# Scratch columns behind the split register waits, and the order of SP's group and weight loads in the PEER tail

A Trainium2 kernel in raw Bass, reviewed for correctness before it was run.

## The reference

~~~python
import math
import jax, jax.numpy as jnp
from jax import lax
import numpy as np
D_MODEL = 2048
BATCH = 1
SEQ = 512
DEPTH = 1
CHUNK = 64
Q_BLOCK = 128
HEAD_DIM = 128
N_FOX_HEADS = 8
N_SB_HEADS = 8
D_FOX = N_FOX_HEADS * HEAD_DIM
D_SB = N_SB_HEADS * HEAD_DIM
D_MIX = D_FOX + D_SB
D_IN = 4 * D_FOX + 3 * D_SB + N_FOX_HEADS
N_KEYS = 128
N_EXPERTS = N_KEYS * N_KEYS
PEER_HEADS = 8
PEER_TOPK = 16
PEER_DKEY = 256
PEER_HALF = PEER_DKEY // 2
PEER_TOK_BLOCK = 128
EPS = 1e-6
kernel_name = "fox_stickbreak_peer_hybrid_block"
def rmsnorm(x, g):
    xf = x.astype(jnp.float32)
    r = lax.rsqrt(jnp.mean(xf * xf, axis=-1, keepdims=True) + EPS)
    return (xf * r).astype(x.dtype) * g
def fox_block(q_blk, k_ctx, v_ctx, c_q, c_k, t0):
    logits = jnp.einsum('bhqd,bhkd->bhqk', q_blk, k_ctx,
                        preferred_element_type=jnp.float32) * (HEAD_DIM ** -0.5)
    logits = logits + c_q[..., :, None] - c_k[..., None, :]
    tq = t0 + jnp.arange(q_blk.shape[2])
    tk = jnp.arange(k_ctx.shape[2])
    mask = tk[None, :] <= tq[:, None]
    logits = jnp.where(mask, logits, -jnp.inf)
    p = jax.nn.softmax(logits, axis=-1)
    return jnp.einsum('bhqk,bhkd->bhqd', p.astype(v_ctx.dtype), v_ctx)
def stick_breaking_block(q_blk, k_ctx, v_ctx, t0):
    z = jnp.einsum('bhqd,bhkd->bhqk', q_blk, k_ctx,
                   preferred_element_type=jnp.float32) * (HEAD_DIM ** -0.5)
    tq = t0 + jnp.arange(q_blk.shape[2])
    tk = jnp.arange(k_ctx.shape[2])
    mask = tk[None, :] < tq[:, None]
    log_beta = jax.nn.log_sigmoid(z)
    log_1mb = jnp.where(mask, jax.nn.log_sigmoid(-z), 0.0)
    suffix = lax.cumsum(log_1mb, axis=3, reverse=True) - log_1mb
    a = jnp.where(mask, jnp.exp(log_beta + suffix), 0.0)
    return jnp.einsum('bhqk,bhkd->bhqd', a.astype(v_ctx.dtype), v_ctx)
def hybrid_mixer(xn, w_in, b_forget, q_norm_g, k_norm_g, w_out):
    B, S, _ = xn.shape
    proj = xn @ w_in
    def heads(t, n_heads):
        return t.reshape(B, S, n_heads, HEAD_DIM).transpose(0, 2, 1, 3)
    o = 0
    q_f = rmsnorm(heads(proj[..., o:o + D_FOX], N_FOX_HEADS), q_norm_g); o += D_FOX
    k_f = rmsnorm(heads(proj[..., o:o + D_FOX], N_FOX_HEADS), k_norm_g); o += D_FOX
    v_f = heads(proj[..., o:o + D_FOX], N_FOX_HEADS); o += D_FOX
    gate_f = jax.nn.sigmoid(proj[..., o:o + D_FOX]); o += D_FOX
    q_s = heads(proj[..., o:o + D_SB], N_SB_HEADS); o += D_SB
    k_s = heads(proj[..., o:o + D_SB], N_SB_HEADS); o += D_SB
    v_s = heads(proj[..., o:o + D_SB], N_SB_HEADS); o += D_SB
    f_logit = proj[..., o:o + N_FOX_HEADS].astype(jnp.float32) + b_forget
    log_f = jax.nn.log_sigmoid(f_logit)
    c = jnp.cumsum(log_f, axis=1).transpose(0, 2, 1)
    fox_out, sb_out = [], []
    for i in range(S // Q_BLOCK):
        t0 = i * Q_BLOCK
        end = t0 + Q_BLOCK
        fox_out.append(fox_block(q_f[:, :, t0:end], k_f[:, :, :end], v_f[:, :, :end],
                                 c[:, :, t0:end], c[:, :, :end], t0))
        sb_out.append(stick_breaking_block(q_s[:, :, t0:end], k_s[:, :, :end],
                                           v_s[:, :, :end], t0))
    fox = jnp.concatenate(fox_out, axis=2).transpose(0, 2, 1, 3).reshape(B, S, D_FOX)
    sb = jnp.concatenate(sb_out, axis=2).transpose(0, 2, 1, 3).reshape(B, S, D_SB)
    mixed = jnp.concatenate([fox * gate_f, sb], axis=-1)
    return mixed @ w_out
def peer_ffn(xn, w_pq, sub_keys, u, v):
    B, S, D = xn.shape
    T = B * S
    xt = xn.reshape(T, D)
    q = (xt @ w_pq).reshape(T, PEER_HEADS, 2, PEER_HALF)
    s = jnp.einsum('thcd,hcnd->thcn', q, sub_keys,
                   preferred_element_type=jnp.float32)
    s1, i1 = lax.top_k(s[:, :, 0], PEER_TOPK)
    s2, i2 = lax.top_k(s[:, :, 1], PEER_TOPK)
    cand = (s1[..., :, None] + s2[..., None, :]).reshape(T, PEER_HEADS, PEER_TOPK * PEER_TOPK)
    cidx = (i1[..., :, None] * N_KEYS + i2[..., None, :]).reshape(T, PEER_HEADS, PEER_TOPK * PEER_TOPK)
    top_s, pos = lax.top_k(cand, PEER_TOPK)
    idx = jnp.take_along_axis(cidx, pos, axis=-1)
    g = jax.nn.softmax(top_s, axis=-1).astype(xn.dtype)
    n_blk = T // PEER_TOK_BLOCK
    E = PEER_HEADS * PEER_TOPK
    def block(args):
        xb, ib, gb = args
        ub = u[ib]
        h = jax.nn.gelu(jnp.einsum('ted,td->te', ub, xb), approximate=False)
        vb = v[ib]
        return jnp.einsum('te,ted->td', gb * h, vb)
    out = lax.map(block, (xt.reshape(n_blk, PEER_TOK_BLOCK, D),
                          idx.reshape(n_blk, PEER_TOK_BLOCK, E),
                          g.reshape(n_blk, PEER_TOK_BLOCK, E)))
    return out.reshape(B, S, D)
def setup_inputs(seed: int = 0) -> dict:
    key = jax.random.key(seed)
    ks = jax.random.split(key, 14)
    f32 = jnp.float32
    nrm = lambda k, shape, scale: jax.random.normal(k, shape, f32) * scale
    return {
        "x": jax.random.normal(ks[0], (BATCH, SEQ, D_MODEL), f32),
        "attn_norm_g": 1.0 + nrm(ks[1], (DEPTH, D_MODEL), 0.02),
        "w_in": nrm(ks[2], (DEPTH, D_MODEL, D_IN), D_MODEL ** -0.5),
        "b_forget": 3.0 + nrm(ks[3], (DEPTH, N_FOX_HEADS), 0.5),
        "q_norm_g": 1.0 + nrm(ks[4], (DEPTH, HEAD_DIM), 0.02),
        "k_norm_g": 1.0 + nrm(ks[5], (DEPTH, HEAD_DIM), 0.02),
        "w_out": nrm(ks[6], (DEPTH, D_MIX, D_MODEL), D_MIX ** -0.5),
        "ffn_norm_g": 1.0 + nrm(ks[7], (DEPTH, D_MODEL), 0.02),
        "w_peer_q": nrm(ks[8], (DEPTH, D_MODEL, PEER_HEADS * PEER_DKEY), D_MODEL ** -0.5),
        "peer_sub_keys": nrm(ks[9], (DEPTH, PEER_HEADS, 2, N_KEYS, PEER_HALF), PEER_HALF ** -0.5),
        "peer_u": nrm(ks[10], (DEPTH, N_EXPERTS, D_MODEL), D_MODEL ** -0.5),
        "peer_v": nrm(ks[11], (DEPTH, N_EXPERTS, D_MODEL), PEER_HEADS ** -0.5),
    }
def reference(x, attn_norm_g, w_in, b_forget, q_norm_g, k_norm_g, w_out,
              ffn_norm_g, w_peer_q, peer_sub_keys, peer_u, peer_v):
    h = x
    for l in range(DEPTH):
        xn = rmsnorm(h, attn_norm_g[l])
        h = h + hybrid_mixer(xn, w_in[l], b_forget[l], q_norm_g[l], k_norm_g[l], w_out[l])
        hn = rmsnorm(h, ffn_norm_g[l])
        h = h + peer_ffn(hn, w_peer_q[l], peer_sub_keys[l], peer_u[l], peer_v[l])
    return h
_drawn_inputs = setup_inputs
def setup_inputs(seed=0):
    import zlib
    import numpy as np
    out = dict(_drawn_inputs(seed))
    spreads = {}
    factors = {'q_norm_g': 7.606, 'k_norm_g': 6.608}
    for name, (base, spread) in spreads.items():
        noise = np.random.default_rng([zlib.crc32(name.encode()), seed]).standard_normal(out[name].shape)
        drawn = base * np.exp(spread * noise) if base else spread * noise
        out[name] = __import__('jax').numpy.asarray(drawn.astype(out[name].dtype))
    for name, factor in factors.items():
        out[name] = (out[name] * factor).astype(out[name].dtype)
    return out
~~~

## The kernel before

This version failed with a data race:

~~~text
RaceCondition: Single-core race (core 0)
WRITE(carry) without proper synchronization with prior op WRITE(carry) which is Pool instruction #253, but this WRITE is only synchronized with Pool instructions through #251.
Prior Instruction I-1021 :  PL TensorTensor wait:S[slotT_done]>=R[Pool_tmp_1018] out=[dt.float32@carry_set:[[2, 128], [1, 1]]] in=[dt.float32@ones_set:[[128, 128], [1, 1]], dt.float32@ones_set:[[128, 128], [1, 1]]] op=AluOpType.mult 
Current Instruction I-1027 :  PL TensorTensor wait:S[gate_done]>=R[Pool_tmp_1024] out=[dt.float32@carry_set:[[2, 128], [1, 1]]] in=[dt.float32@ones_set:[[128, 128], [1, 1]], dt.float32@ones_set:[[128, 128], [1, 1]]] op=AluOpType.mult 
~~~

Parts that the change does not touch are left out, as marked.

~~~python
from contextlib import ExitStack
import concourse.bass as bass
from concourse import mybir
F32 = mybir.dt.float32
F32R = mybir.dt.float32r
BF16 = mybir.dt.bfloat16
U32 = mybir.dt.uint32
ALU = mybir.AluOpType
ACT = mybir.ActivationFunctionType
AX = mybir.AxisListType
P = 128
T = 512
D = 2048
TB = T // P
KC = D // P
HD = 128
NFOX = 8
NSB = 8
HEADS = NFOX + NSB
PH = 8
TOPK = 16
NKEYS = 128
GRP = 4
NGRP = NKEYS // GRP
CH = D // 512
LAG = 8
GT = 32
NGC = T // GT
EPS = 1e-6
SCALE = float(HD) ** -0.5
LOWEST = -3.0e38
MASKED = -1.0e30
N_FOX = 1
N_SB = N_FOX + 4 * NFOX
N_OUT = N_SB + 3 * NSB
N_PQ = N_OUT + CH * (HEADS // 4)
N_PRO = N_PQ + 2 * PH
N_MAIN = N_PRO + GRP * LAG
N_TAIL = N_MAIN + 2 * GRP * (NGRP - LAG)
N_END = N_TAIL + GRP * LAG
M_PQ = N_OUT
M_PRO = M_PQ + 2 * PH
M_MAIN = M_PRO + GRP * LAG
TOPK_STEPS = 23
FOX_OFF = [P * i * (i + 1) // 2 for i in range(TB + 1)]
COL_OFF = [0]
for _j in range(TB):
    COL_OFF.append(COL_OFF[-1] + P * (TB - _j))
TRI = FOX_OFF[TB]
def build(nc, x, attn_g, w_in, b_forget, q_g, k_g, w_out, ffn_g, w_pq, sub_keys, u, v, out):
    ctx = ExitStack()
    with ctx:
        def sb(name, shape, dt=F32):
            return ctx.enter_context(nc.sbuf_tensor(name, shape, dt))
        def sem(name):
            return ctx.enter_context(nc.semaphore(name))
        score_dram = nc.dram_tensor("score_scratch", [TB, P, 2 * PH * NKEYS], F32, kind="Internal").ap()
        gate_dram = nc.dram_tensor("gate_scratch", [NGC, P, NKEYS * GT], F32, kind="Internal").ap()
        act_dram = nc.dram_tensor("act_scratch", [NKEYS, P, T], F32, kind="Internal").ap()
        acc = sb("acc", [P, TB, D])
        mixed = acc[:].rearrange("p a b -> p (a b)")
        xh = sb("xh", [P, KC, T], F32R)
        xl = sb("xl", [P, KC, T], F32R)
        raw = [sb(f"raw{s}", [P, D]) for s in range(2)]
        wh = [sb(f"wh{s}", [P, D], F32R) for s in range(2)]
        wl = [sb(f"wl{s}", [P, D], F32R) for s in range(2)]
        gh = sb("gh", [P, GRP * T], F32R)
        gl = sb("gl", [P, GRP * T], F32R)
        gate_hi = sb("gate_hi", [P, P], F32R)
        ident = sb("ident", [P, P])
        ones = sb("ones", [P, P])
        neg_ones = sb("neg_ones", [P, P])
        neg_tri = sb("neg_tri", [P, P])
        strict = sb("strict", [P, P])
        iota128 = sb("iota128", [P, P])
        iota16 = sb("iota16", [P, TOPK])
        ident_b = sb("ident_b", [P, P], BF16)
        fox_mask = sb("fox_mask", [P, P], BF16)
        sb_mask = sb("sb_mask", [P, P], BF16)
        gains = sb("gains", [P, 2, KC])
        qk_gain = sb("qk_gain", [P, 3])
        bf = sb("bf", [PH, 1])
        eps = sb("eps", [P, 1])
        stat = sb("stat", [P, 16])
        fox_stat = sb("fox_stat", [P, 16])
        carry = sb("carry", [P, 2])
        arena = sb("arena", [P, 10700])
        def at(o, n, parts=P):
            return arena[0:parts, o:o + n]
        rows = [at(0, D), at(D, D)]
        scaled = [at(2 * D, 512), at(2 * D + 512, 512)]
        q_raw, k_raw, q_sq, k_sq, qn, kn, vT, gT, vtok = (at(512 * i, 512) for i in range(9))
        prob = at(4608, TRI)
        probT = at(4608 + TRI, TRI)
        sp_ = at(4608 + 2 * TRI, TRI)
        o_ = 4608 + 3 * TRI
        cl = at(o_, 512, 64)
        cr = at(o_ + 512, 512, 64)
        csum = at(o_ + 1024, 512, PH)
        ftmp = at(4608, 512, PH)
        flog = at(4608 + 512, 512, PH)
        sel = ident[0:PH, 0:PH]
        keysT = at(0, 2 * PH * NKEYS).rearrange("p (j n) -> p j n", n=NKEYS)
        qp = [at(2048, 512), at(2560, 512)]
        s_out = [at(3072, 512), at(3584, 512)]
        gate_piece = at(0, NKEYS * GT)
        s_cur = at(4096, 2048)
        o_ = 6144
        top_v = at(o_, 256).rearrange("p (h c k) -> p h c k", h=PH, c=2)
        top_i = at(o_ + 256, 256).bitcast(U32).rearrange("p (h c k) -> p h c k", h=PH, c=2)
        top_if = at(o_ + 512, 256)
        best = at(o_ + 768, 128)
        pos = at(o_ + 896, 128).bitcast(U32)
        pos2 = at(o_ + 1024, 256).bitcast(U32)
        pos2f = at(o_ + 1280, 256)
        slots = at(o_ + 1536, 384).rearrange("p (a b) -> p a b", a=3)
        slotT = at(o_ + 1920, 384).rearrange("p (a b) -> p a b", a=3)
        gate_lo = at(o_ + 2304, 128)
        gsum = at(o_ + 2432, 16)
        weight = at(o_ + 2448, 128)
        h_out = [at(9216, 512), at(9728, 512)]
        h_grp = at(4096, GRP * T)
        g_grp = at(6144, GRP * T)
        banks = [ctx.enter_context(nc.psum_tensor(f"bank{b}", [P, 512], F32)) for b in range(8)]
        gemm_bank = [banks[4], banks[5]]
        CHUNK_BANKS = [[banks[6], banks[7], banks[4], banks[5]], banks[0:4]]
        score_dram_j = score_dram.rearrange("b p (j n) -> j p b n", n=NKEYS)
        gate_groups = gate_dram.rearrange("c p (g n) -> g p c n", n=GRP * GT)
        act_groups = act_dram.rearrange("(g e) p t -> g p e t", e=GRP)
        x_loaded = sem("x_loaded")
        const_loaded = sem("const_loaded")
        const_base = sem("const_base")
        const_ready = sem("const_ready")
        raw_loaded = [sem(f"raw_loaded{s}") for s in range(2)]
        hi_done = sem("hi_done")
        lo_done = sem("lo_done")
        unit_done = sem("unit_done")
        freed = [sem(f"gemm_freed{s}") for s in range(2)]
        sumsq_done = sem("sumsq_done")
        root_done = sem("root_done")
        inv_done = sem("inv_done")
        row_scaled = sem("row_scaled")
        turned = sem("turned")
        gained = sem("gained")
        xh_done = sem("xh_done")
        xl_done = sem("xl_done")
        act_step = sem("act_step")
        dve_step = sem("dve_step")
        csum_done = sem("csum_done")
        sq_done = sem("sq_done")
        ss_done = sem("ss_done")
        rms_done = sem("rms_done")
        rinv_done = sem("rinv_done")
        qk_normed = sem("qk_normed")
        c_ready = sem("c_ready")
        logits_done = sem("logits_done")
        nmax_done = sem("nmax_done")
        exp_done = sem("exp_done")
        rsum_inv = sem("rsum_inv")
        prob_done = sem("prob_done")
        vt_done = sem("vt_done")
        vtok_done = sem("vtok_done")
        pt_done = sem("pt_done")
        pt_out = sem("pt_out")
        o_done = sem("o_done")
        gate_step = sem("gate_step")
        mixed_done = sem("mixed_done")
        zt_done = sem("zt_done")
        abs_done = sem("abs_done")
        ln_step = sem("ln_step")
        sp_done = sem("sp_done")
        tri_done = sem("tri_done")
        at_done = sem("at_done")
        chunk_done = sem("chunk_done")
        chunk_out = sem("chunk_out")
        keys_loaded = sem("keys_loaded")
# ... lines 177 to 195 left out
        w_hi = sem("w_hi")
        w_lo = sem("w_lo")
        y_stored = sem("y_stored")
        mix_hi = sem("mix_hi")
# ... lines 200 to 214 left out
        def split_lo(pool, k, i=0, stride=0):
            s = k % 2
            pool.wait_ge(hi_done, k + 1 + stride * i)
            nc.gpsimd.tensor_tensor(wl[s][:], raw[s][:], wh[s][:].bitcast(F32),
                                    ALU.subtract).then_inc(lo_done, 1)
        def gemm(pe, k, m, i=0, stride=0, mstride=0):
# ... lines 221 to 241 left out
                    begin = first and e == 0
                    end = final and e == GRP - 1
                    if begin:
                        prev(tb)
                    nc.tensor.matmul(bank[:], a_hi(e)[:, rows_], w_h[:, e], start=begin, stop=False)
                    nc.tensor.matmul(bank[:], a_hi(e)[:, rows_], w_l[:, e], start=False, stop=False)
                    mm = nc.tensor.matmul(bank[:], a_lo(e)[:, rows_], w_h[:, e], start=False, stop=end)
                    if end and tb < TB - 1:
                        mm.then_inc(chunk_done, 1)
            mm.then_inc(unit_done, 1)
        def add_chunk(dve, k, cc, c, odd, i=0, stride=0, cstride=0):
            for tb in range(TB):
                if tb < TB - 1:
                    dve.wait_ge(chunk_done, (TB - 1) * cc + tb + 1 + (TB - 1) * cstride * i)
                else:
                    dve.wait_ge(unit_done, k + 1 + stride * i)
                dst = acc[:, tb, c * 512:(c + 1) * 512] if isinstance(c, int) else \
                    acc[:, tb, bass.ds(c * 512, 512)]
                nc.vector.tensor_tensor(dst, CHUNK_BANKS[odd][tb][:], dst, ALU.add).then_inc(chunk_out, 1)
        def norm_act(act, z):
            for tb in range(TB):
                r = TB * z + tb
                if tb >= 2:
                    act.wait_ge(turned, 16 * z + 4 * (tb - 1))
                nc.scalar.activation(rows[tb % 2], acc[:, tb, :], ACT.Square,
                                     accum_out=stat[:, tb:tb + 1]).then_inc(sumsq_done, 1)
                act.wait_ge(sumsq_done, r + 1)
                nc.scalar.activation(stat[:, 4 + tb:5 + tb], stat[:, tb:tb + 1], ACT.Sqrt,
                                     bias=eps[:, 0:1], scale=1.0 / D).then_inc(root_done, 1)
                if tb:
                    norm_hi(act, z, tb - 1)
            norm_hi(act, z, TB - 1)
        def norm_hi(act, z, tb):
            for a in range(4):
                g = 16 * z + 4 * tb + a
                act.wait_ge(gained, g + 1)
                nc.scalar.activation(xh[:, 4 * a:4 * a + 4, tb * P:(tb + 1) * P],
                                     scaled[g % 2].rearrange("p (c t) -> p c t", c=4),
                                     ACT.Copy).then_inc(xh_done, 1)
        def norm_dve(dve, z):
            for tb in range(TB):
                r = TB * z + tb
                dve.wait_ge(root_done, r + 1)
                nc.vector.reciprocal(stat[:, 8 + tb:9 + tb], stat[:, 4 + tb:5 + tb]).then_inc(inv_done, 1)
                dve.wait_ge(inv_done, r + 1)
                nc.vector.tensor_scalar(rows[tb % 2], acc[:, tb, :], stat[:, 8 + tb:9 + tb], None,
                                        ALU.mult).then_inc(row_scaled, 1)
                for a in range(4):
                    g = 16 * z + 4 * tb + a
                    dve.wait_ge(turned, g + 1)
                    if a >= 2 or tb:
                        dve.wait_ge(xl_done, g - 1)
                    elif z:
                        dve.wait_ge(xl_done, 16 * z)
                    nc.vector.tensor_tensor(
                        scaled[g % 2].rearrange("p (c t) -> p c t", c=4),
                        banks[(4 * tb + a) % 8][:].rearrange("p (c t) -> p c t", c=4),
                        gains[:, z, 4 * a:4 * a + 4].unsqueeze(2).broadcast_to([P, 4, P]),
                        ALU.mult).then_inc(gained, 1)
                    dve.wait_ge(xh_done, g + 1)
                    nc.vector.tensor_tensor(
                        xl[:, 4 * a:4 * a + 4, tb * P:(tb + 1) * P],
                        scaled[g % 2].rearrange("p (c t) -> p c t", c=4),
                        xh[:, 4 * a:4 * a + 4, tb * P:(tb + 1) * P].bitcast(F32),
                        ALU.subtract).then_inc(xl_done, 1)
        def norm_pe(pe, z):
            for tb in range(TB):
                pe.wait_ge(row_scaled, TB * z + tb + 1)
                for a in range(4):
                    g = 16 * z + 4 * tb + a
                    if tb >= 2:
                        pe.wait_ge(gained, g - 7)
                    bank = banks[(4 * tb + a) % 8]
                    for j in range(4):
                        c = 4 * a + j
                        mm = nc.tensor.transpose(bank[:, j * P:(j + 1) * P],
                                                 rows[tb % 2][:, c * P:(c + 1) * P], ident[:])
                    mm.then_inc(turned, 1)
        def n_of(k, i, stride):
            return k + stride * i
        def zero(n):
            return isinstance(n, int) and n <= 0
        def wait_from(eng, s, n):
            if not zero(n):
                eng.wait_ge(s, n)
        def wait_apart(eng, s, n):
            if isinstance(n, int):
                wait_from(eng, s, n)
                return
            eng.wait_ge(s, n)
            if eng.engine == nc.gpsimd.engine:
                nc.gpsimd.tensor_tensor(carry[:, 0:1], ones[:, 0:1], ones[:, 0:1], ALU.mult)
            else:
                nc.vector.memset(carry[:, 1:2], 0.0)
        def evacuated(eng, m, i=0, ms=0):
            eng.wait_ge(freed[m % 2], m // 2 + 1 + (ms // 2) * i)
        def fox_at(buf, i):
            return buf[:, FOX_OFF[i]:FOX_OFF[i + 1]]
        def col_at(buf, j):
            return buf[:, COL_OFF[j]:COL_OFF[j + 1]]
        def mixed_at(h):
            if isinstance(h, int):
                return mixed[:, h * T:(h + 1) * T]
            return mixed[:, bass.ds(h * T, T)]
        @block.sync
        def _(sp):
            for tb in range(TB):
                sp.dma_start(acc[:, tb, :], x[tb * P:(tb + 1) * P, :]).then_inc(x_loaded, 16)
            sp.dma_start(gains[:, 0, :], attn_g).then_inc(const_loaded, 16)
            sp.dma_start(gains[:, 1, :], ffn_g).then_inc(const_loaded, 16)
            sp.dma_start(qk_gain[:, 0:1], q_g).then_inc(const_loaded, 16)
            sp.dma_start(qk_gain[:, 1:2], k_g).then_inc(const_loaded, 16)
            sp.dma_start(bf[:], b_forget).then_inc(const_loaded, 16)
            for n in range(3):
                load(sp, n, w_in[n])
            with sp.Fori(0, (N_OUT - 3) // 2) as i:
                for k in (3, 4):
                    load(sp, k, w_in[i * 2 + k], i, 2)
            load(sp, N_OUT, w_out[0])
            load(sp, N_OUT + 1, w_out[1])
            for tb in range(TB):
                sp.wait_ge(mix_lo, tb + 1)
                sp.dma_start(acc[:, tb, :], x[tb * P:(tb + 1) * P, :]).then_inc(x_loaded, 16)
            with sp.Fori(0, 7) as i:
                for k in (2, 3):
                    load(sp, N_OUT + k, w_out[i * 2 + k], i, 2)
            load(sp, N_PQ, w_pq[0])
            load(sp, N_PQ + 1, w_pq[1])
            sp.wait_ge(xl_done, 32)
            sp.dma_start(keysT, sub_keys).then_inc(keys_loaded, 16)
            def store_scores(j0, i=0):
                j = j0 + 2 * i
                sp.wait_ge(score_out, j + 1)
                sp.dma_start(score_dram_j[j], s_out[j0 % 2].rearrange("p (b n) -> p b n", b=TB)
                             ).then_inc(score_stored[j0 % 2], 16)
            with sp.Fori(0, 7) as i:
                for k in (2, 3):
                    load(sp, N_PQ + k, w_pq[i * 2 + k], i, 2)
                    store_scores(k - 2, i)
            load(sp, N_PRO, u[0])
            store_scores(14)
            load(sp, N_PRO + 1, u[1])
            store_scores(15)
            def store_h(et, m, slot, i=0, ms=0, step=0):
                evacuated(sp, m, i, ms)
                sp.dma_start(act_dram[et], h_out[slot]).then_inc(h_stored[slot], 16)
            def choice_sp(tb):
                for s in range(2):
                    if isinstance(tb, int) and tb == 0:
                        sp.wait_ge(score_stored[s], 16 * PH)
                wait_from(sp, topk_step, tb * TOPK_STEPS)
                sp.dma_start(s_cur, score_dram[tb]).then_inc(cur_loaded, 16)
                for k in range(8):
                    load(sp, N_PRO + k + 2, u[tb * 8 + (k + 2)], tb, 8)
                    store_h(tb * 8 + k, M_PRO + k, k % 2, tb, 8)
                    if k >= 4:
                        q = k - 4
                        sp.wait_ge(gate_out, tb * 32 + 8 * (q + 1))
                        sp.dma_start(gate_dram[tb * 4 + q], gate_piece).then_inc(gate_stored, 16)
            choice_sp(0)
            with sp.Fori(1, TB) as tb:
                choice_sp(tb)
            def load_group(g):
                for s in range(2):
                    sp.wait_ge(h_stored[s], g * 32 + 32)
                sp.dma_start(h_grp.rearrange("p (e t) -> p e t", e=GRP), act_groups[g]).then_inc(grp_loaded, 16)
                sp.dma_start(g_grp.rearrange("p (c n) -> p c n", c=NGC), gate_groups[g]).then_inc(grp_loaded, 16)
            sp.wait_ge(gate_stored, 16 * NGC)
            load_group(0)
            def main_sp(g, last):
                for k in range(8):
                    kk = k + 2
                    if kk < 4:
                        src = u[g * 4 + (GRP * LAG + kk)]
                    elif kk < 8:
                        src = v[g * 4 + (kk - 4)]
                    elif not last:
                        src = u[g * 4 + (GRP * (LAG + 1) + kk - 8)]
                    else:
                        src = v[g * 4 + 4 + (kk - 8)]
                    load(sp, N_MAIN + kk, src, g, 8)
                    if k < 4:
                        store_h(g * 4 + (GRP * LAG + k), M_MAIN + k, k % 2, g, 4)
                    if k == 4:
                        sp.wait_ge(w_lo, g * 4 + 4)
                        load_group(g + 1)
            with sp.Fori(0, NGRP - LAG - 1) as g:
                main_sp(g, False)
            main_sp(NGRP - LAG - 1, True)
            def tail_sp(g, r):
                for c in range(CH):
                    load(sp, N_TAIL + 4 * r + c + 2, v[g * 4 + (4 * (NGRP - LAG) + 4 * r + c + 2)], g, 4)
                sp.wait_ge(w_lo, (g + r) * 4 + 4 * (NGRP - LAG) + 4)
                load_group(g + (NGRP - LAG + 1 + r))
            with sp.Fori(0, 6, 2) as g:
                tail_sp(g, 0)
                tail_sp(g, 1)
            tail_sp(6, 0)
            for c in range(2):
                load(sp, N_TAIL + 28 + c + 2, v[4 * (NGRP - LAG) + 28 + c + 2])
            out_t = out.rearrange("(b p) d -> p b d", p=P)
            for c in range(CH):
                sp.wait_ge(chunk_out, 8 + 4 * (4 * NGRP + c + 1))
                sp.dma_start(out_t[:, :, c * 512:(c + 1) * 512],
                             acc[:, :, c * 512:(c + 1) * 512]).then_inc(y_stored, 16)
            sp.wait_ge(y_stored, 16 * CH)
        @block.gpsimd
        def _(pool):
            nc.gpsimd.memset(ones[:], 1.0)
            nc.gpsimd.memset(neg_ones[:], -1.0)
            nc.gpsimd.memset(ident[:], 0.0)
            nc.gpsimd.memset(fox_mask[:], 0.0)
            nc.gpsimd.memset(eps[:], EPS)
            nc.gpsimd.memset(cl, 0.0)
            nc.gpsimd.memset(cr, 0.0).then_inc(const_base, 1)
            pool.wait_ge(const_base, 1)
            nc.gpsimd.memset(cl[32:40], -1.0)
            nc.gpsimd.memset(cr[0:PH], 1.0).then_inc(const_base, 1)
            pool.wait_ge(const_base, 2)
            nc.gpsimd.iota(iota128[:], [[1, P]], base=0, channel_multiplier=0,
                           allow_small_or_imprecise_dtypes=True)
            nc.gpsimd.iota(iota16[:], [[1, TOPK]], base=0, channel_multiplier=0,
                           allow_small_or_imprecise_dtypes=True)
            nc.gpsimd.affine_select(out=neg_tri[:], in_=neg_ones[:], compare_op=ALU.is_ge, fill=0.0,
                                    base=0, pattern=[[-1, P]], channel_multiplier=1)
            nc.gpsimd.affine_select(out=strict[:], in_=ones[:], compare_op=ALU.is_gt, fill=0.0,
                                    base=0, pattern=[[1, P]], channel_multiplier=-1)
            nc.gpsimd.affine_select(out=sb_mask[:], in_=fox_mask[:], compare_op=ALU.is_gt, fill=MASKED,
                                    base=0, pattern=[[1, P]], channel_multiplier=-1)
            nc.gpsimd.affine_select(out=ident[:], in_=ident[:], compare_op=ALU.not_equal, fill=1.0,
                                    base=0, pattern=[[-1, P]], channel_multiplier=1).then_inc(const_base, 1)
            pool.wait_ge(const_base, 3)
            nc.gpsimd.affine_select(out=fox_mask[:], in_=fox_mask[:], compare_op=ALU.is_ge, fill=MASKED,
                                    base=0, pattern=[[-1, P]], channel_multiplier=1)
            nc.gpsimd.tensor_copy(ident_b[:], ident[:]).then_inc(const_ready, 1)
            with pool.Fori(0, N_PRO // 2) as i:
                split_lo(pool, 0, i, 2)
                split_lo(pool, 1, i, 2)
            split_lo(pool, N_PRO - 1)
            split_lo(pool, N_PRO)
            def choice_pool(tb):
                for k in range(4):
                    split_lo(pool, N_PRO + 1 + k, tb, 8)
                wait_apart(pool, slotT_done, tb + 1)
                for q in range(4):
                    for b in range(8 * q, 8 * q + 8):
                        wait_apart(pool, gate_done, tb * 32 + (b - 1))
                        for t in range(4):
                            o = (b % 2) * 512 + t * P
                            last = nc.gpsimd.tensor_scalar(gh[:, o:o + P], iota128[:],
                                                           slotT[:, 1, 4 * b + t:4 * b + t + 1], None,
                                                           ALU.is_equal)
                        last.then_inc(hot_b, 1)
                    split_lo(pool, N_PRO + 5 + q, tb, 8)
            choice_pool(0)
            with pool.Fori(1, TB) as tb:
                choice_pool(tb)
            with pool.Fori(0, (N_END - N_MAIN - 1) // 2) as i:
                split_lo(pool, N_MAIN + 1, i, 2)
                split_lo(pool, N_MAIN + 2, i, 2)
            if (N_END - N_MAIN - 1) % 2:
                split_lo(pool, N_END - 1)
        @block.scalar
        def _(act):
            act.wait_ge(const_ready, 1)
            act.wait_ge(x_loaded, 16 * TB)
            norm_act(act, 0)
            split_hi(act, 0)
            split_hi(act, 1)
            def forget_act():
                evacuated(act, 0)
                nc.scalar.activation(ftmp, flog, ACT.Abs).then_inc(act_step, 1)
                act.wait_ge(act_step, 1)
                nc.scalar.activation(ftmp, ftmp, ACT.Exp, scale=-1.0).then_inc(act_step, 1)
                act.wait_ge(act_step, 2)
                nc.scalar.activation(ftmp, ftmp, ACT.Ln, bias=ones[0:PH, 0:1]).then_inc(act_step, 1)
            def gate_act(p):
                act.wait_ge(unit_done, p * 4 + 5)
                wait_from(act, mixed_done, p)
                nc.scalar.activation(gT, gemm_bank[0][:], ACT.Exp, scale=-1.0).then_inc(freed[0], 1)
            def exp_act(p):
                wait_from(act, pt_done, p * 4)
                for i in range(TB):
                    act.wait_ge(nmax_done, p * 4 + i + 1)
# ... lines 526 to 562 left out
            def softplus_act(s):
# ... lines 564 to 569 left out
                act.wait_ge(ln_step, s * 2 + 1)
                nc.scalar.activation(prob, prob, ACT.Ln, bias=ones[:, 0:1]).then_inc(ln_step, 1)
            def weight_act(s):
                for j in range(TB):
# ... lines 574 to 654 left out
            def main_act(g):
                for k in range(8):
                    if 1 <= k <= 4:
                        gelu_act(N_MAIN + k - 1, M_MAIN + k - 1, (k - 1) % 2, g, 4,
                                 g * 32 + 8 * (GRP * LAG + (k - 1 - (k - 1) % 2)))
                    split_hi(act, N_MAIN + k + 1, g, 8)
                    if k < 4:
# ... lines 662 to 664 left out
                        nc.scalar.activation(gh[:, k * T:(k + 1) * T], h_grp[:, k * T:(k + 1) * T],
                                             ACT.Copy).then_inc(w_hi, 1)
            with act.Fori(0, NGRP - LAG) as g:
                main_act(g)
            def tail_w_act(g, r, first=False):
                if not first:
                    act.wait_ge(unit_done, g * 4 + (N_TAIL + 4 * (r - 1)))
                for j in range(GRP):
                    act.wait_ge(w_gated, (g + (NGRP - LAG + r)) * 4 + j + 1)
                    nc.scalar.activation(xh[:, 4 * (r % 2) + j, :], h_grp[:, j * T:(j + 1) * T],
                                         ACT.Copy).then_inc(w_hi, 1)
# ... lines 676 to 689 left out
        def _(dve):
            dve.wait_ge(const_ready, 1)
            dve.wait_ge(const_loaded, 16 * 5)
            dve.wait_ge(x_loaded, 16 * TB)
            nc.vector.tensor_scalar(qk_gain[:, 2:3], qk_gain[:, 0:1], SCALE, None, ALU.mult)
            norm_dve(dve, 0)
            def copy_out(k, dst, i=0, stride=0):
# ... lines 697 to 703 left out
            def prob_dve(p):
# ... lines 705 to 708 left out
                for i in range(TB):
                    dve.wait_ge(rsum_inv, p * 4 + i + 1)
                    nc.vector.tensor_scalar(fox_at(prob, i), fox_at(prob, i), fox_stat[:, 8 + i:9 + i],
                                            None, ALU.mult).then_inc(prob_done, 1)
            def vtok_dve(a):
                dve.wait_ge(vt_done, a + 1)
# ... lines 715 to 719 left out
            def gate_dve(p):
# ... lines 721 to 725 left out
                dve.wait_ge(o_done, p + 1)
                nc.vector.tensor_tensor(mixed_at(p), banks[6][:], gT, ALU.mult).then_inc(mixed_done, 1)
            def decay_dve(h):
                wait_from(dve, logits_done, h * 4)
                pick = sel[:, h:h + 1] if isinstance(h, int) else sel[:, bass.ds(h, 1)]
                nc.vector.tensor_scalar(cl[0:PH], csum, pick, None, ALU.mult)
                nc.vector.tensor_scalar(cr[32:32 + PH], csum, pick, None, ALU.mult).then_inc(c_ready, 1)
            def rms_dve(h):
                for c, buf in enumerate((q_sq, k_sq)):
                    dve.wait_ge(rms_done, h * 2 + c + 1)
                    nc.vector.reciprocal(buf, buf).then_inc(rinv_done, 1)
                for c, (buf, src, dst) in enumerate(((q_sq, q_raw, qn), (k_sq, k_raw, kn))):
                    dve.wait_ge(rinv_done, h * 2 + c + 1)
                    nc.vector.scalar_tensor_tensor(out=dst, in0=src, scalar=qk_gain[:, 2 - c:3 - c], in1=buf,
                                                   op0=ALU.mult, op1=ALU.mult).then_inc(qk_normed, 1)
            def fox_dve(h, p):
                if p is not None:
# ... lines 743 to 755 left out
                else:
# ... lines 757 to 759 left out
                    dve.wait_ge(dve_step, 1)
                    nc.vector.tensor_tensor_scan(csum, cr[0:PH], flog, 0.0, ALU.mult,
                                                 ALU.add).then_inc(csum_done, 1)
                    dve.wait_ge(csum_done, 1)
# ... lines 764 to 769 left out
            def softplus_dve(s):
# ... lines 771 to 775 left out
                for j in range(TB):
                    dve.wait_ge(sp_done, s * 8 + j + 1)
                    diag = col_at(sp_, j)[:, 0:P]
                    nc.vector.tensor_tensor(diag, diag, strict[:], ALU.mult).then_inc(sp_done, 1)
            def mixed_dve(s):
                dve.wait_ge(o_done, s + (NFOX + 1))
# ... lines 782 to 830 left out
            def choice_dve(tb):
# ... lines 832 to 881 left out
                for c in range(2):
# ... lines 883 to 885 left out
                    step(nc.vector.tensor_tensor(
                        look, look, idx_f[:, :, c, :].unsqueeze(2).broadcast_to([P, PH, TOPK, TOPK]), ALU.mult))
                    step(nc.vector.tensor_reduce(slots[:, c, :], look_s, AX.X, ALU.add))
                dve.wait_ge(gexp_done, tb + 1)
                step(nc.vector.tensor_reduce(gsum[:, 0:PH], weight_h, AX.X, ALU.add))
                step(nc.vector.reciprocal(gsum[:, PH:2 * PH], gsum[:, 0:PH]))
                nc.vector.tensor_tensor(slots[:, 2, :].rearrange("p (h k) -> p h k", h=PH), weight_h,
                                        gsum[:, PH:2 * PH].unsqueeze(2).broadcast_to([P, PH, TOPK]),
                                        ALU.mult).then_inc(slots_done, 1)
                dve.wait_ge(slots_turned, tb + 1)
                step(nc.vector.tensor_copy(slotT.rearrange("p a b -> p (a b)"), banks[0][:, 0:3 * P]))
# ... lines 897 to 900 left out
                for b in range(32):
                    wait_from(dve, gate_done, tb * 32 + (b - 1))
                    for t in range(4):
                        o = (b % 2) * 512 + t * P
                        n = 4 * b + t
                        nc.vector.tensor_scalar(gh[:, 1024 + o:1024 + o + P], iota128[:],
                                                slotT[:, 0, n:n + 1], gate_hi[:, n:n + 1].bitcast(F32),
                                                ALU.is_equal, ALU.mult)
                        last = nc.vector.tensor_scalar(gl[:, o:o + P], iota128[:],
                                                       slotT[:, 0, n:n + 1], gate_lo[:, n:n + 1],
                                                       ALU.is_equal, ALU.mult)
                    last.then_inc(hot_a, 1)
                assert count[0] == TOPK_STEPS, count[0]
# ... lines 914 to 916 left out
            def gate_group(g, hi_of, lo_of):
                dve.wait_ge(grp_loaded, g * 32 + 32)
                for j in range(GRP):
                    mine = h_grp[:, j * T:(j + 1) * T].rearrange("p (c t) -> p c t", c=NGC)
                    nc.vector.tensor_tensor(
                        mine, mine, g_grp.rearrange("p (c e t) -> p c e t", c=NGC, e=GRP)[:, :, j, :],
                        ALU.mult).then_inc(w_gated, 1)
                for j in range(GRP):
                    dve.wait_ge(w_hi, g * 4 + j + 1)
                    nc.vector.tensor_tensor(lo_of(j), h_grp[:, j * T:(j + 1) * T], hi_of(j).bitcast(F32),
                                            ALU.subtract).then_inc(w_lo, 1)
            with dve.Fori(0, NGRP - LAG) as g:
                gate_group(g, lambda j: gh[:, j * T:(j + 1) * T], lambda j: gl[:, j * T:(j + 1) * T])
                for c in range(CH):
                    add_chunk(dve, N_MAIN + GRP + c, 4 + c, c, c % 2, g, 8, 4)
            def tail_w_dve(g, r):
                b = 4 * (r % 2)
                gate_group(g + (NGRP - LAG + r), lambda j: xh[:, b + j, :], lambda j: xl[:, b + j, :])
            def tail_dve(g, r, last=False):
                if not last:
                    tail_w_dve(g, r + 1)
                for c in range(CH):
                    add_chunk(dve, N_TAIL + 4 * r + c, 4 + 4 * (NGRP - LAG + r) + c, c, c % 2, g, 4, 4)
            tail_w_dve(0, 0)
            with dve.Fori(0, 6, 2) as g:
# ... lines 942 to 946 left out
        def _(pe):
# ... lines 948 to 951 left out
            def sumsq_pe(h):
                for c, buf in enumerate((q_sq, k_sq)):
                    pe.wait_ge(sq_done, h * 2 + c + 1)
                    if c == 0:
                        wait_from(pe, pt_out, h * 4)
                    nc.tensor.matmul(banks[c][:], ones[:], buf, start=True, stop=True).then_inc(ss_done, 1)
            def logits_pe(p):
                pe.wait_ge(qk_normed, p * 2 + 2)
# ... lines 960 to 1105 left out
            pe.wait_ge(gate_out, TB * 32)
            with pe.Fori(0, NGRP - LAG) as g:
                for k in range(GRP):
                    m = M_MAIN + k
# ... lines 1110 to 1112 left out
                for c in range(CH):
# ... lines 1114 to 1117 left out
                    if c == 0:
                        pe.wait_ge(w_lo, g * 4 + 4)
                    chunk_unit(pe, N_MAIN + GRP + c, c % 2, True, True,
                               lambda e: gh[:, e * T:(e + 1) * T], lambda e: gl[:, e * T:(e + 1) * T],
                               bank_free, g, 8)
            def tail_pe(g, r):
                pe.wait_ge(w_lo, (g + (NGRP - LAG + r)) * 4 + 4)
                for c in range(CH):
                    base = 4 * (4 + 4 * (NGRP - LAG + r) + c)
                    chunk_unit(pe, N_TAIL + 4 * r + c, c % 2, True, True,
                               lambda e: xh[:, 4 * r + e, :], lambda e: xl[:, 4 * r + e, :],
# ... lines 1129 to 1132 left out
_INS = ["x", "attn_g", "w_in", "b_forget", "q_g", "k_g", "w_out", "ffn_g", "w_pq", "sub_keys", "u", "v"]
def kernel(x, attn_norm_g, w_in, b_forget, q_norm_g, k_norm_g, w_out, ffn_norm_g, w_peer_q,
# ... lines 1135 to 1149 left out
    data = {
# ... lines 1151 to 1161 left out
        "u": np.ascontiguousarray(arr(peer_u)[0].reshape(NKEYS, P, KC, P).transpose(0, 3, 2, 1)
                                  ).reshape(NKEYS, P, D),
        "v": np.ascontiguousarray(arr(peer_v)[0].reshape(NGRP, GRP, P, CH, 512).transpose(0, 3, 2, 1, 4)
                                  ).reshape(-1, P, D),
    }
    nc = bacc.Bacc("TRN2", target_bir_lowering=False, num_devices=1)
    args, arrays = [], {}
    for name in _INS:
        a = np.ascontiguousarray(data[name])
        arrays[f"in_{name}"] = a
        args.append(nc.dram_tensor(f"in_{name}", a.shape, mybir.dt.from_np(a.dtype), kind="ExternalInput").ap())
    args.append(nc.dram_tensor("out_y", (T, D), F32, kind="ExternalOutput").ap())
# ... lines 1174 to 1178 left out
~~~

## The change

`wait_apart` puts a register-valued wait on a tiny dummy instruction, and all dummies of one engine used to write the same `carry` column. The change widens `carry` to 96 columns and gives every traced call its own, so neighbouring dummies no longer write the same bytes. In `tail_sp` the prefetch of the next expert group now precedes the four `v` loads, so the gating of the next group does not wait behind weight slots that later units must free.

~~~diff
--- before.py
+++ after.py
@@ -82,9 +82,10 @@
         bf = sb("bf", [PH, 1])
         eps = sb("eps", [P, 1])
         stat = sb("stat", [P, 16])
         fox_stat = sb("fox_stat", [P, 16])
-        carry = sb("carry", [P, 2])
+        carry = sb("carry", [P, 96])
+        carried = [0]
         arena = sb("arena", [P, 10700])
         def at(o, n, parts=P):
             return arena[0:parts, o:o + n]
         rows = [at(0, D), at(D, D)]
@@ -328,12 +329,14 @@
             if isinstance(n, int):
                 wait_from(eng, s, n)
                 return
             eng.wait_ge(s, n)
+            own = carry[:, carried[0]:carried[0] + 1]
+            carried[0] += 1
             if eng.engine == nc.gpsimd.engine:
-                nc.gpsimd.tensor_tensor(carry[:, 0:1], ones[:, 0:1], ones[:, 0:1], ALU.mult)
+                nc.gpsimd.tensor_tensor(own, ones[:, 0:1], ones[:, 0:1], ALU.mult)
             else:
-                nc.vector.memset(carry[:, 1:2], 0.0)
+                nc.vector.memset(own, 0.0)
         def evacuated(eng, m, i=0, ms=0):
             eng.wait_ge(freed[m % 2], m // 2 + 1 + (ms // 2) * i)
         def fox_at(buf, i):
             return buf[:, FOX_OFF[i]:FOX_OFF[i + 1]]
@@ -428,12 +431,12 @@
             with sp.Fori(0, NGRP - LAG - 1) as g:
                 main_sp(g, False)
             main_sp(NGRP - LAG - 1, True)
             def tail_sp(g, r):
+                sp.wait_ge(w_lo, (g + r) * 4 + 4 * (NGRP - LAG) + 4)
+                load_group(g + (NGRP - LAG + 1 + r))
                 for c in range(CH):
                     load(sp, N_TAIL + 4 * r + c + 2, v[g * 4 + (4 * (NGRP - LAG) + 4 * r + c + 2)], g, 4)
-                sp.wait_ge(w_lo, (g + r) * 4 + 4 * (NGRP - LAG) + 4)
-                load_group(g + (NGRP - LAG + 1 + r))
             with sp.Fori(0, 6, 2) as g:
                 tail_sp(g, 0)
                 tail_sp(g, 1)
             tail_sp(6, 0)
~~~

## The check

The check is the build for the chip, then a run in the instruction-level simulator with its race detector on. The run must end, and the outputs must be finite and agree with the reference within bounds. The ways it can end:

A. it passes
B. a data race: two accesses to the same memory (SBUF, PSUM or DRAM) that nothing orders, a PSUM bank conflict among them
C. a semaphore race: a wait that different increments can meet, or an increment or clear that is not ordered with a wait and can change what the wait sees
D. deadlock or hang: instructions wait on each other for ever, whether the build finds the cycle, the simulator stops, or the run times out
E. NaN or inf turns up in an output or on the way
F. wrong values: finite, but they differ from the reference by more than the check allows
G. a read of memory that was never written or still holds another tile's data, or an access out of bounds
H. the build refuses the kernel: no space, an operand or instruction that the hardware rules do not allow, or a check of the builder such as low-precision accumulation
I. the chip stops the program with an error

## The review, before the run

**1. `carry` within a trip (the earlier race).** The two racing writes were the dummy for `slotT_done` and the dummy for `gate_done` at b=0, both on `carry[:, 0:1]`. Now `own = carry[:, carried[0]:carried[0] + 1]` differs for each traced call. Pool and Vector share one counter, so they cannot meet either. Nothing reads `carry`.

**2. `carry` across trips.** The body of `pool.Fori(1, TB)` is traced once, so trip 2 writes the columns of trip 1 again.
- By the end of trip 1, Pool has waited for `gate_done >= 32 + 30 = 62`. That count means PE has consumed `hot_b` for the first 30 steps of the trip.
- Those `hot_b` increments come from Pool instructions later than the dummies of columns 0 to 30, so rewriting them is ordered.
- Columns 31 and 32 are rewritten only near the end of trip 2, after waits up to `gate_done >= 93` and 94. These cover all of trip 1.
- The race message speaks of "Pool instructions through #251", so a later synchronised Pool instruction covers the earlier ones.

**3. Column count.** `choice_pool(0)` passes integers and takes the `wait_from` path, so it uses no columns. The loop body uses 1 + 32 = 33. That leaves 63 for Vector call sites in omitted code. The visible Vector gate loop uses `wait_from`. Overflow looks unlikely, but it cannot be closed from the visible lines.

**4. SBUF space.** The large tensors (`acc`, `xh`, `xl`, `raw`, `wh`, `wl`, `gh`, `gl`) take 160 KiB per partition. The arena takes 42,800 bytes, and constants, statistics and `carry` about 5 KB. The total is near 211.8 KB against about 212,992 usable bytes (224 KiB less 16 KiB of scratch, the Trainium skill's "SBUF — State Buffer"). The extra 376 bytes fit.

**5. `tail_sp` deadlock.** At entry to r=0, SP has loaded up to N_TAIL+1, since the last main trip ends at N_MAIN+184+9.
- It waits for `w_lo >= 100`, the end of group 24. Group 24 was loaded by `main_sp(NGRP - LAG - 1, True)`, and the main units end at N_TAIL-1. Both needs are already met.
- Group 25 is then loaded before units N_TAIL+2 to N_TAIL+5. Vector runs `tail_w_dve(g, r + 1)` before the adds that free banks, so it gets its group without needing those weights.
- For r=1, `w_lo >= 104` needs only `unit_done >= N_TAIL` and group 25.
- For r=2, the ACT wait needs `unit_done >= N_TAIL + 4`. Those weights were issued by the end of r=0, and the bank frees follow group 25. No cycle appears.
- The old order could lock if ACT gates the next group before it splits N_TAIL+3. The new order removes that dependence.

**6. Reuse of `h_grp` and `g_grp`.** The overwrite still follows the same `w_lo` wait. Each `w_lo` operation follows `w_hi`, so ACT's and Vector's reads are finished. `grp_loaded` rises by 32 per group, and only one group is in flight.

**7. Counts.** The tail loads indices 2 to 29 in seven calls, then 30 and 31. Groups 25 to 31 are fetched once each. The last wait is `w_lo >= 124`, which is 31 groups of four. Index parity holds because the stride is 4 and g steps by 2.

**8. Output wait.** 132 chunk additions give 528, and the final wait is 536. The offset 8 has to come from omitted code. The change does not touch this.

**9. Hot buffers.** Slot b%2 of `gh` is reused at `gate_done >= tb*32 + b - 1`, exactly two steps back. At b=0 this gives `tb*32 - 1`, which covers step 30 of the previous trip.

**10. Numerics and uninitialised reads.** No arithmetic changes. The dummies read only `ones`, which is set at the start.

The least trusted place is what the earlier race hid: the rest of trips 1 to 3, the main loop and the tail. Next come the omitted Vector uses of `wait_apart`.

Chances: A 0.62, B 0.12, C 0.04, D 0.09, E 0.01, F 0.05, G 0.02, H 0.04, I 0.01.

Forecast: A

## The result

The version passed the check.

## Why

The failing run and this passing one decide the first point. The earlier message names two Pool writes of `carry`: I-1021, waiting on `slotT_done`, and I-1027, waiting on `gate_done`. These are the adjacent dummies at the top of the `choice_pool` loop body. Both wrote `carry[:, 0:1]`, and the second was "only synchronized with Pool instructions through #251" while the first was #253. Same-engine program order did not count as an ordering.

**Within a trip.** `own = carry[:, carried[0]:carried[0] + 1]` with `carried[0] += 1` gives each traced call its own column. The body uses 33: one for `slotT_done`, then column 1+b for step b. Nothing in the printed lines reads `carry`.

**Across trips.** The columns are fixed when the body is traced, so the next trip rewrites them, and an order for that can be read off `wait_apart(pool, gate_done, tb * 32 + (b - 1))`.
- The last wait of trip tb=1 is 32 + 30 = 62, which means 30 steps of that trip are consumed. Pool's `last.then_inc(hot_b, 1)` for steps 0 to 29 follows the dummies in columns 0 to 30.
- Columns 31 and 32 are rewritten in trip tb=2 after waits for 93 and 94, which cover the whole of the trip before.

This needs PE to raise `gate_done` only after taking `hot_b`. Those PE lines are left out; the clean race detector supports it.

**Small slips, not run.** One column shared between neighbouring dummies is the version that failed. With 32 columns, step 31 would have taken column 32, past the end of the tensor. At 96 columns, `carry` is 384 bytes per partition. The tensors printed come to about 211.7 KB against about 212,800 usable bytes, so there is little to spare, and the build accepted it.

**The tail.** In code order, `tail_sp` now waits for `w_lo`, loads the next group, then loads four `v` blocks.
- At g=0, r=0 it waits for 4·24 + 4 = 100, the end of group 24, which the last main trip loaded. SP has by then issued units up to N_TAIL+1.
- Group 25 goes out before N_TAIL+2 to N_TAIL+5. Vector needs it early, because `tail_dve` calls `tail_w_dve(g, r + 1)` before `add_chunk`.
- At r=1 the wait is 104, the end of group 25. ACT needs `unit_done >= N_TAIL` for it, and all main weights are already issued.
- At g=2, r=0 the wait is 108. ACT then needs `unit_done >= N_TAIL + 4`, whose weights went out by the first call. None of these waits points at a load that stands behind it in SP's order; the order of ACT's own tail calls is left out, and there the run's ending is the evidence.

**Reuse of `h_grp` and `g_grp`.** Each refill still follows the `w_lo` wait for the group before it. Vector raises `w_lo` after waiting for ACT's `w_hi`, so all readers are finished. Had `load_group` been moved above that wait, the DMA could have overwritten a group being read (not run).

**Counts.** Seven tail calls fetch groups 25 to 31 and units N_TAIL+2 to N_TAIL+29; the last two loads follow. SP's final `w_lo` wait is 124, which is 31 groups of four.

**Not settled.** The earlier run stopped at the race, so nothing shows whether the old tail order would have locked. It depends on ACT lines that are left out. Nor does any run separate the two parts of the change.

## On a chip

The order of SP, ACT, Vector and PE in the tail on a chip follows from the semaphore counts in the code, not from a chip run. That a waiting dummy also holds the Pool work behind it rests on the Trainium skill's "TensorE: Matmul & The Clock Gate", which calls GpSimd a strict FIFO per Q7 core. No chip timing or accuracy is shown.

## The review in hindsight

The forecast was right. The deciding step was to look past the separate columns inside one trip and ask what orders the rewrite in the next. The figures 62, 93 and 94, set against columns 0 to 30, 31 and 32, closed that. The trace of the tail at r=0, r=1 and r=2 answered the deadlock suspicion in the same way, with real counts, as far as the printed lines go.

One small weakness: "That count means PE has consumed `hot_b` for the first 30 steps of the trip" is stated flatly, though the PE side of the gate loop is left out. It should have been marked as an assumption, as was done for the Vector call sites. The remark on the old tail order was rightly kept conditional.

Its choice of least trusted place was sensible: a run that stops at a race says nothing of the code after it.

## What to carry to other kernels

Treat scratch that exists only to carry a wait as a real buffer: two unread writes from one engine were still reported as a race. When each call site gets its own slot inside a runtime loop, find the semaphore wait that orders a slot's rewrite in the next trip, and count the slots against the tensor's width. When loads on an in-order queue are reordered, list for each wait which loads already stand ahead of it, and check that a refill still follows the wait that proves its readers finished.
